# A change to a kernel

A Trainium2 kernel in raw Bass. Each change is traced through the code before it is run; then its result is given, and at the end why.

## The inputs

From the reference program:

~~~python
D_MODEL = 1024
BATCH = 1
SEQ = 256
DEPTH = 2
GRID_W = 64
CTX_LEN = 256
N_EVEN = (DEPTH + 1) // 2
N_ODD = DEPTH // 2
H_A = 4
DK_A = 128
DV_A = 128
H_B = 4
DK_B = 64
DV_B = 128
CONV_W = 3
CHUNK = 32
MIX_W = H_A * DV_A + H_B * DV_B
N_HEADS_C = 8
N_KV_C = 2
GROUP_C = N_HEADS_C // N_KV_C
HEAD_DIM = 128
AXIS_DIM = HEAD_DIM // 2
Q_BLOCK = 128
ROPE_THETA = 10000.0
D_QKV_C = (N_HEADS_C + 2 * N_KV_C) * HEAD_DIM
D_FF = ((8 * D_MODEL // 3 + 255) // 256) * 256
AB_SPLIT = (H_A * DK_A, H_A * DV_A, H_A * DV_A, H_A * DK_A, H_A * DK_A,
            2 * H_B * DK_B, H_B * DV_B, H_B * DV_B, 4 * H_B)
D_AB_IN = sum(AB_SPLIT)
CHUNK_2 = 64
N_MIXERS = 2
N_CONV_LAYERS = (DEPTH + 1) // 2
N_GDN_LAYERS = DEPTH // 2
CONV_WIDTH = 3
GDN_HEADS = 8
GDN_HEAD_DIM = D_MODEL // GDN_HEADS
GDN_QK_DIM = GDN_HEADS * GDN_HEAD_DIM
GDN_V_DIM = GDN_HEADS * GDN_HEAD_DIM
GDN_CONV_WIDTH = 4
GDN_IN_DIM = 2 * GDN_QK_DIM + 2 * GDN_V_DIM + 2 * GDN_HEADS
N_GROUPS = 8
TOP_K = 2
def setup_inputs(seed=0):
    out = dict(first_inputs(seed))
    for name, value in second_inputs(seed + 1).items():
        if name != "x":
            out[name + "_2"] = value
    return out
def setup_inputs(seed=0):
    import zlib
    import numpy as np
    out = dict(_drawn_inputs(seed))
    spreads = {}
    factors = {'hgrn_lb': 3.114,
     'ab_out_g': 4.707,
     'attn_qk_g': 8.0,
     'gdn_norm_w_2': 32.196,
     'moe_group_b_2': 4.625,
     'moe_expert_b_2': 13.532}
    for name, (base, spread) in spreads.items():
        noise = np.random.default_rng([zlib.crc32(name.encode()), seed]).standard_normal(out[name].shape)
        drawn = base * np.exp(spread * noise) if base else spread * noise
        out[name] = __import__('jax').numpy.asarray(drawn.astype(out[name].dtype))
    for name, factor in factors.items():
        out[name] = (out[name] * factor).astype(out[name].dtype)
    return out
~~~

## The kernel

This version passes the check below. Parts that the changes do not touch are left out, as marked.

~~~python
from contextlib import ExitStack
import numpy as np
import concourse.bass as bass
from concourse import mybir
F32 = mybir.dt.float32
ALU = mybir.AluOpType
ACT = mybir.ActivationFunctionType
AX_X = mybir.AxisListType.X
P = 128
D = 1024
KC = D // P
SEQ = 256
NT = 2 * SEQ
# ... lines 14 to 16 left out
SLOTS = 6
# ... lines 18 to 28 left out
ROWS = 36
# ... lines 30 to 61 left out
class Counts:
# ... lines 63 to 65 left out
        self.tp = 0
# ... lines 67 to 71 left out
    def slots(self, n):
        at = [(self.pos + i) % SLOTS for i in range(n)]
        self.pos += n
        return at
# ... lines 76 to 80 left out
def build(nc, I, out):
    ctx = ExitStack()
    with ctx:
# ... lines 84 to 86 left out
        def sem(name):
            if name not in made:
                made[name] = ctx.enter_context(nc.semaphore(name))
            return made[name]
        ps = ctx.enter_context(nc.psum_tensor("ps", [P, 8, 512], F32))
# ... lines 92 to 94 left out
        hT = sb("hT", [P, KC, NT])
# ... lines 96 to 101 left out
        ident = sb("ident", [P, P])
        s_le_t = sb("s_le_t", [P, P])
        s_ge_t = sb("s_ge_t", [P, P])
# ... lines 105 to 112 left out
        cond = sb("cond", [P, 3, KC])
# ... lines 114 to 116 left out
        ARENA = 23330
        arena = sb("arena", [P, ARENA])
        class Area:
            def __init__(self, at=0):
                self.at = at
            def __call__(self, *shape, parts=P):
                n = int(np.prod(shape))
                v = arena[0:parts, self.at:self.at + n]
                self.at += n
                assert self.at <= ARENA, self.at
# ... lines 127 to 133 left out
        A = Area()
        v_tok = A(4, 4, 129)
        gate = A(4, D)
        o = A(4, D)
        hg_at = A.at
        hg_q0 = A(2, NT)
        hg_z0 = A(2, 2, NT)
# ... lines 141 to 147 left out
        w_gates = A(KC, 2, ROWS)
        gate_bias = A(2)
        w_conv = A(4, 3)
        colsT = A(2, 4, ROWS)
        tmp_at = A.at
        T1, T2, E1, E2, E3, E4 = (A(2, NT) for _ in range(6))
        chunk_masks = A(2, P)
        chunk_starts = A(NT)
        lat_scale, lat_shift = (v.rearrange("p a b -> p (a b)") for v in (T1, T2))
        A = Area(hg_at)
        rows_a, rows_b, rows_c, rows_d, rows_e, rows_f = (A(NT, parts=ROWS) for _ in range(6))
        out_g = hg_q0.rearrange("p a b -> p (a b)")
        qk = o[:, :, 512:1024]
        ml_v = h.rearrange("p b (s e) -> p (b s) e", s=2)
# ... lines 162 to 168 stand in the diff
        sig = A(2, EH)
        swish = A(2, EH)
        hid = A(2, 2, EH)
        hidT = A(2, 2, 2 * P)
        moe_gates = A(2, N_EXPERTS + 2)
# ... lines 174 to 193 left out
        A = Area()
# ... lines 195 to 200 left out
        kT = A(2, NT)
        prob = A(2, NT)
# ... lines 203 to 208 left out
        A = Area()
# ... lines 210 to 213 left out
        A = Area()
# ... lines 215 to 248 left out
        mod_dram = nc.dram_tensor("mod_dram", [6, 6 * D], F32).ap()
        slot_filled = [sem(f"slot_filled_{s}") for s in range(2 * SLOTS + 1)]
        block_done, gu_evacuated = sem("block_done"), sem("gu_evacuated")
        tp_full, tp_evacuated = sem("tp_full"), sem("tp_evacuated")
# ... lines 253 to 276 left out
        ROW = {"l0": 0, "l0c": 1, "l1": 2, "l1c": 3, "b0": 4, "b1": 5}
# ... lines 278 to 288 left out
        STRIPS, STRIP = 4, 128
        GROUP = STRIPS * STRIP
        GROUPS_PER_LAYER = 6 * D // GROUP
        ADA_B = (2, 2, 2, 2, 2, 1, 1, 1)
        FIRST_GROUPS = 4
        ADA_BEFORE_B = FIRST_GROUPS + 7 + 24
        N_ADA = ADA_BEFORE_B + sum(ADA_B)
        assert N_ADA == GROUPS_PER_LAYER * len(ADA)
        group_rows = junk[:, 0:4 * STRIP].rearrange("p (b c) -> p b c", b=4)
# ... lines 298 to 326 left out
            return pairs
        PAIRS = pairs_by_release()
        SPREAD_BANK = [{1: 2, 0: 4}, {1: 6, 0: 0}]
        FIRST_BANK = (0, 1, 6, 7)
        def spread_view(v, r):
# ... lines 332 to 337 stand in the diff
            return name, j, (0 if len(rows) == 2 else 2), len(rows), rows[0], GROUP * i
        def ada_rows_through(g):
            return sum(ada_group_of(i)[3] for i in range(g % 4, g + 1, 4))
        def ada_stores_through(g):
            return sum(ada_group_of(i)[3] for i in range(FIRST_GROUPS, g + 1))
        def row_all(ap1d):
            return ap1d.rearrange("(o n) -> o n", o=1).broadcast_to([P, ap1d.shape[0]])
        block = ctx.enter_context(nc.Block())
        @block.sync
        def _(sp):
# ... lines 348 to 351 left out
            def sp_loop(count):
                if count > 0:
                    with sp.Fori(0, count) as r:
# ... lines 355 to 359 left out
            def fill(s, src, free=None):
                free = free_at[s] if free is None else free
# ... lines 362 to 386 left out
            def ada_groups(count):
                for _ in range(count):
                    name, j, _, _, _, col = ada_group_of(ada_next[0])
                    ada_next[0] += 1
                    s = n.two_slots(PAIRS)
                    fill_two(s, I[name][j][:, col:col + GROUP])
                    ada_free[s] = ada_free[s + 1] = ada_next[0]
# ... lines 394 to 406 left out
            def mlp(count, units_of):
# ... lines 408 to 412 left out
                pairs = (count - 2) // 2
# ... lines 414 to 419 left out
                rest = [units_of(i) for i in range(2 + 2 * pairs, count)]
                total = count
# ... lines 422 to 555 left out
        def _(pool):
# ... lines 557 to 567 left out
            def pre():
# ... lines 569 to 571 left out
                row = mod_dram[ROW[which]]
                load(v_scale[:, :], row_all(row[(3 * half + 1) * D:(3 * half + 2) * D]), sem("vectors_loaded"))
                load(v_shift[:, :], row_all(row[3 * half * D:(3 * half + 1) * D]), sem("vectors_loaded"))
# ... lines 575 to 578 left out
            def post():
# ... lines 580 to 583 left out
                row = mod_dram[ROW[which]]
                load(v_gate[:, :], row_all(row[(3 * half + 2) * D:(3 * half + 3) * D]), sem("vectors_loaded"))
# ... lines 586 to 588 left out
            for i, c in enumerate((I["c"][0], I["c_ctx"], I["c_2"][0])):
                load(cond[:, i, :], c.rearrange("(p k) -> p k", k=KC), sem("cond_loaded"))
            for dst, src in ((ident, "ident"), (s_le_t, "s_le_t"), (s_ge_t, "s_ge_t")):
                load(dst[:, :], I[src], constants_loaded)
            def group_bias(g):
                name, j, _, m_, _, col = ada_group_of(g)
# ... lines 595 to 598 left out
            def group_store(g):
                _, _, _, m_, row, col = ada_group_of(g)
                pool.wait_ge(sem("ada_rows_ready"), g + 1)
# ... lines 602 to 621 left out
            for d in range(2):
                for part in range(2):
                    at = 4 * (2 * d + part)
# ... lines 625 to 712 left out
        def _(pe):
# ... lines 714 to 754 left out
            def transposes(srcs, parts=P):
                i = n.tp
                if i >= 2:
                    pe.wait_ge(tp_evacuated, i - 1)
# ... lines 759 to 770 left out
            def norm_tiles(tiles, between=None):
                for i, _ in enumerate(tiles):
                    if i == 1 and between is not None:
                        between()
                    norm_turned()
            def mixer_half(slots, i, half, at):
                return products(ps[:, 2 * (i % 2) + half, :], lambda k: hT[:, k, at:at + P], slots[2 * half:2 * half + 2])
            def mixer_out(tiles, col0, begun=None):
# ... lines 779 to 781 left out
                pe.wait_ge(tp_evacuated, n.tp)
                if begun is not None:
                    pe.matmul(ps[:, 4, 0:1], ident[:, :], ident[:, 0:1], start=True, stop=True).then_inc(begun, 1)
# ... lines 785 to 792 left out
            def mlp(total, col0, last=True, lead=False):
# ... lines 794 to 803 left out
                def turn(i_par, gu_wait, tp_wait):
                    pe.wait_ge(gu_evacuated, gu_wait)
                    pe.wait_ge(tp_evacuated, tp_wait)
                    for j in range(2):
                        for t in range(2):
                            m = pe.transpose(ps[:, 6 + (tp0 + i_par) % 2, j * EH + t * P:j * EH + (t + 1) * P],
                                             hid[:, i_par, t, j::2], ident[:, :])
                    m.then_inc(tp_full, 1)
                def down(i_par, tp_wait, fill_wait, first=False):
                    s = 3 * i_par + 2
                    pe.wait_ge(slot_filled[s], fill_wait(s))
                    pe.wait_ge(tp_evacuated, tp_wait)
# ... lines 816 to 824 left out
                for t in range(2):
                    if lead:
                        norm_turned()
                        pe.wait_ge(tp_evacuated, n.tp)
# ... lines 829 to 852 left out
                n.gu += 2 * total
                n.tp += total
                n.block += 3 * total
                n.pos = 3 * total
# ... lines 857 to 873 stand in the diff
            fills = []
            def fill_bank(f, s, count):
                i = len(fills)
                assert FILLS[i] == f, (FILLS[i], f)
                if i >= 2:
                    pe.wait_ge(*fills[i - 2])
                fills.append((s, count))
# ... lines 881 to 907 left out
            def conditioning():
                g = ada_next[0]
                ada_groups(1, fill_bank(("ada", g), sem("ada_rows_ready"), g + 1))
            def gate_rows(part):
                bank = fill_bank(("rows", part), sem("ml_gates_read"), part + 1)
                for k in range(KC):
                    m = pe.matmul(ps[0:ROWS, bank, :], w_gates[:, k, part, :], hT[:, k, :], start=k == 0, stop=k == KC - 1)
                m.then_inc(sem("ml_gates"), 1)
            for g in range(2):
                ada_groups(1, FIRST_BANK[g])
            pe.wait_ge(constants_loaded, 48)
            for g in range(4):
                if g < 2:
                    ada_groups(1, FIRST_BANK[g + 2])
                v, half = divmod(g, 2)
                pe.wait_ge(sem("ada_rows_ready"), g + 1)
                for r in (1, 0):
                    for u in range(STRIPS):
                        one = ident[:, 32 * u + r:32 * u + r + 1].broadcast_to([P, P])
                        m = pe.matmul(ps[:, SPREAD_BANK[v][r] + half, STRIP * u:STRIP * (u + 1)], one, group_rows[:, g, :],
# ... lines 928 to 930 left out
            for t in range(4):
# ... lines 932 to 934 left out
                if t >= 2:
                    pe.wait_ge(tp_evacuated, n.tp)
# ... lines 937 to 940 left out
                pe.wait_ge(tp_evacuated, n.tp)
# ... lines 942 to 956 left out
            for i in range(8):
                hd, d = divmod(i, 2)
# ... lines 959 to 963 left out
                for t in range(4):
                    c = slice(t * P, (t + 1) * P)
                    m = pe.matmul(ps[:, 4, c], E2[:, d, c], E1[:, d, c], start=True, stop=True)
                m.then_inc(sem("hg_scores"), 1)
                pe.wait_ge(tp_evacuated, n.tp)
                for t in range(4):
                    m = pe.transpose(ps[:, 7, t * P:(t + 1) * P], E4[:, d, t * P:(t + 1) * P], ident[:, :])
# ... lines 971 to 988 left out
                pe.wait_ge(tp_evacuated, n.tp)
# ... lines 990 to 993 left out
                for c in range(NSC):
                    t, q = c // 4, 32 * (c % 4)
                    m = pe.matmul(ps[:, c % 4, t * P:(t + 1) * P],
                                  T2[q:q + 32, d, t * P:(t + 1) * P], v_tok[q:q + 32, t, hd, 0:P],
# ... lines 998 to 1017 left out
                for t in range(4):
                    c0 = ps[:, 4, t * P:(t + 1) * P]
                    m = pe.matmul(c0, T1[:, d, t * P:(t + 1) * P], v_tok[:, t, hd, 0:P],
# ... lines 1021 to 1036 left out
            assert len(fills) == len(FILLS) and n.block == S1_BLOCKS
            pe.wait_ge(gu_evacuated, n.gu)
            pe.wait_ge(sem("ada_rows_ready"), ada_next[0])
            pe.wait_ge(sem("ml_rows"), 1)
            for src in (rows_e, rows_f):
# ... lines 1042 to 1069 stand in the diff
                        seg, own = divmod(ti, 2)
                        keys = [s for s in range(2 * seg, 2 * seg + 2) if (s <= ti if d == 0 else s >= ti)]
# ... lines 1072 to 1078 stand in the diff
            pe.wait_ge(sem("ada_rows_ready"), ada_next[0])
            n.align()
            def mixed_tiles(src, tiles):
                for t in tiles:
                    n.h += 1
# ... lines 1084 to 1094 left out
            def mixed_out(t, half):
                if half == 0:
                    pe.wait_ge(tp_evacuated, mixed_turned[t])
# ... lines 1098 to 1120 left out
            for t in (0, 1, 2, 3):
                norm_turned()
                pe.wait_ge(tp_evacuated, n.tp)
# ... lines 1124 to 1138 left out
            pe.wait_ge(tp_evacuated, n.tp)
# ... lines 1140 to 1145 left out
            def scores(i):
                t, hd = divmod(i, 8)
# ... lines 1148 to 1151 left out
            def weighted(i):
                t, hd = divmod(i, 8)
                pe.wait_ge(tp_evacuated, prob_turned[i])
                for s in range(4):
                    m = pe.matmul(ps[:, 2 * t + hd // 4, (hd % 4) * P:(hd % 4 + 1) * P], av[:, s, hd // 4, :], probT[:, i % 2, s, :],
                                  start=s == 0, stop=s == 3)
                m.then_inc(sem("at_out"), 1)
            scores(0)
            scores(1)
            for i in range(N_AT):
# ... lines 1162 to 1167 left out
                if i == 6:
                    pe.wait_ge(tp_evacuated, q1_turned)
# ... lines 1170 to 1190 left out
            pe.wait_ge(tp_evacuated, n.tp)
# ... lines 1192 to 1215 left out
            def shared_down(i, tp0):
                s = 3 * i + 2
                filled(s)
                pe.wait_ge(tp_evacuated, tp0 + i + 1)
# ... lines 1220 to 1226 left out
            def moe(l):
                norm_tiles(LAT, open_sums)
                pe.wait_ge(tp_evacuated, n.tp)
# ... lines 1230 to 1259 left out
                pe.wait_ge(tp_evacuated, n.tp)
# ... lines 1261 to 1264 left out
                def one_round(c, parity, landed, last=False):
# ... lines 1266 to 1287 left out
                    pe.transpose(ps[:, 7, P:2 * P], sel_gated[:, 1, :], ident[:, :]).then_inc(S("sel_turned"), 1)
# ... lines 1289 to 1332 left out
            pe.wait_ge(tp_evacuated, n.tp)
# ... lines 1334 to 1404 left out
            pe.wait_ge(tp_evacuated, n.tp)
# ... lines 1406 to 1412 left out
            pe.wait_ge(tp_evacuated, n.tp)
# ... lines 1414 to 1460 left out
            pe.wait_ge(tp_evacuated, n.tp)
            pe.wait_ge(x_updated, n.x)
            for t in range(2):
                if t == 1:
                    mixed_tiles(g_o, (1,))
                    pe.wait_ge(tp_evacuated, n.tp)
                    pe.matmul(ps[:, 4, 0:1], ident[:, :], ident[:, 0:1], start=True, stop=True).then_inc(sem("arena_passed_on"), 1)
# ... lines 1468 to 1474 left out
        def _(act):
# ... lines 1476 to 1505 left out
            def update_tile(i, complete):
# ... lines 1507 to 1512 left out
                tell(nc.scalar.activation(ys[:, 1:2], ys[:, 0:1], ACT.Sqrt, bias=eps_t[:, :]), sem("y_rms_ready"))
# ... lines 1514 to 1530 left out
            def mlp(total, last=True, ahead=None, updated=True):
# ... lines 1532 to 1536 left out
                def turn(i_par, full):
                    act.wait_ge(tp_full, full)
                    nc.scalar.copy(hidT[:, i_par, :, :], ps[:, 6 + (tp0 + i_par) % 2, :].rearrange("p (a b) -> p a b", a=2)) \
                        .then_inc(tp_evacuated, 1)
# ... lines 1541 to 1572 left out
            tell(nc.scalar.activation(cond_sig[:, :, :], cond[:, :, :], ACT.Sigmoid), sem("cond_sig_ready"))
            act.wait_ge(sem("mean_square"), 1)
            tell(nc.scalar.activation(stat[:, 1, 0:4], stat[:, 0, 0:4], ACT.Sqrt, scale=1.0 / D, bias=eps_t[:, :]), sem("rms_ready"))
            act.wait_ge(sem("vectors_spread"), 2)
            nc.scalar.copy(v_shift[:, :], spread_view(0, 1)).then_inc(sem("spread_read"), 1)
            nc.scalar.copy(lat_shift, spread_view(0, 0)).then_inc(sem("spread_read"), 1)
# ... lines 1579 to 1587 left out
            def sigmoids(i):
                hd, d = divmod(i, 2)
# ... lines 1590 to 1592 left out
                tell(nc.scalar.activation(hg_z[hd][d], hg_z[hd][d], ACT.Sigmoid, scale=-1.0), sem("hg_sig"))
            def decays(i):
# ... lines 1595 to 1599 left out
                tell(nc.scalar.activation(E1[:, d, :], E4[:, d, :], ACT.Exp), sem("act_step"))
                tell(nc.scalar.activation(E2[:, d, :], E4[:, d, :], ACT.Exp, scale=-1.0), sem("act_step"))
                tell(nc.scalar.activation(E3[:, d, :], T2[:, d, :], ACT.Exp), sem("act_step"))
                tell(nc.scalar.activation(E4[:, d, :], T1[:, d, :], ACT.Exp), sem("hg_exp"))
            def hg_block(j):
                part, hd = divmod(j - 6, 2)
                dst = hg_q[2 + hd] if part == 0 else hg_z[2 + hd][part - 1]
                nc.scalar.copy(dst, block(("hg", j))).then_inc(gu_evacuated, 1)
            def ml_v_block(t):
                nc.scalar.copy(ml_v[:, t, :], block(("ml_v", t))).then_inc(gu_evacuated, 1)
# ... lines 1610 to 1613 left out
            tell(nc.scalar.activation(lbs[:, 0:3, :, :], lbs[:, 0:3, :, :], ACT.Exp), sem("lb_exp"))
# ... lines 1615 to 1622 left out
            for i in range(8):
# ... lines 1624 to 1630 left out
                tell(nc.scalar.copy(T2[:, i % 2, :], ps[:, 7, :]), tp_evacuated)
# ... lines 1632 to 1652 left out
                elif i == 4:
                    act.wait_ge(sem("exp_input"), 2)
                    tell(nc.scalar.activation(rows_c, rows_c, ACT.Exp, scale=-1.0), sem("act_step"))
                    tell(nc.scalar.activation(rows_c, rows_c, ACT.Ln, bias=1.0), sem("ml_log"))
                elif i == 5:
                    ml_v_block(0)
                    act.wait_ge(sem("ml_m"), 1)
                    tell(nc.scalar.activation(rows_b, rows_b, ACT.Exp, scale=-1.0), sem("ml_em"))
# ... lines 1661 to 1663 left out
            act.wait_ge(gu_evacuated, n.gu)
            act.wait_ge(sem("hg_out"), 8)
            for t in range(4):
                nc.scalar.copy(v_tok[:, t, :, 0:P], ml_v[:, t, :].rearrange("p (h e) -> p h e", h=4)).then_inc(sem("ml_v_ready"), 1)
            for i in range(2):
# ... lines 1669 to 1681 stand in the diff
            mixed_tiles(range(4), 0)
            act.wait_ge(sem("mod_stored"), 16 * ada_stores_through(N_ADA - 1))
            b1 = n.block
            n.block += 4
            nc.scalar.preload_act_table(ACT.Sqrt)
# ... lines 1687 to 1700 left out
            def qkv_block(j, dst):
                act.wait_ge(block_done, b_y + j + 1)
                act.wait_ge(gu_evacuated, g0 + j)
                nc.scalar.copy(dst, ps[:, 4 + (g0 + j) % 2, :]).then_inc(gu_evacuated, 1)
# ... lines 1705 to 1737 left out
            nc.scalar.preload_act_table(ACT.Exp)
            def exp_of(i):
                act.wait_ge(sem("at_max"), i + 1)
                tell(nc.scalar.activation(prob[:, i % 2, :], ps[:, 4 + i % 2, :], ACT.Exp, scale=float(P) ** -0.5,
                                          bias=smax[:, i % 2, 1:2], accum_out=smax[:, i % 2, 2:3]), sem("at_exp"))
# ... lines 1743 to 1759 left out
            def moe(l):
# ... lines 1761 to 1770 left out
                def shared_turned(i):
                    act.wait_ge(tp_full, tp0 + i + 1)
                    nc.scalar.copy(hidT[:, i, :, :], ps[:, 6 + (tp0 + i) % 2, :].rearrange("p (a b) -> p a b", a=2)) \
                        .then_inc(tp_evacuated, 1)
                shared_sigmoid(0, b0 + 1)
                shared_sigmoid(1, b0 + 2)
                for t in range(2):
                    act.wait_ge(sem("rt_shifted"), 2 * l + t + 1)
                    tell(nc.scalar.activation(rt1[:, t, 0:N_GROUPS], rt1[:, t, 0:N_GROUPS], ACT.Exp, accum_out=rt1[:, t, 8:9]), sem("act_step"))
                    tell(nc.scalar.activation(rt1[:, t, 9:10], rt1[:, t, 9:10], ACT.Exp), sem("rt_exp"))
# ... lines 1781 to 1794 left out
                def one_round(c):
                    act.wait_ge(S("gathered"), c + 1)
                    nc.scalar.copy(x_slots[:, 0:4, :], ps[:, 4, :].rearrange("p (a b) -> p a b", a=4)).then_inc(S("x_slots_lo"), 1)
# ... lines 1798 to 1800 left out
                    nc.scalar.copy(q_hidT, ps[:, 7, SEQ:512].rearrange("p (a b) -> p a b", a=2)).then_inc(S("quad_hidT"), 1)
                    act.wait_ge(S("sel_turned"), c + 1)
                    nc.scalar.copy(sel_T, ps[:, 7, 0:SEQ]).then_inc(S("sel_T_ready"), 1)
                    act.wait_ge(S("quad_down"), c + 1)
                    nc.scalar.copy(z_slots[:, 0:512], ps[:, 4, :]).then_inc(S("z_lo"), 1)
# ... lines 1806 to 1820 left out
            def squared(i):
                part, t = divmod(i, 2)
# ... lines 1823 to 1826 left out
            for c in range(24):
# ... lines 1828 to 1833 left out
                if c == 4:
                    act.wait_ge(sem("gd_ba_read"), 1)
                    tell(nc.scalar.activation(g_t[:, 1, :], g_t[:, 1, :], ACT.Sigmoid), sem("act_step"))
                    tell(nc.scalar.activation(g_t[:, 3, :], g_t[:, 3, :], ACT.Exp, scale=-1.0), sem("act_step"))
                    tell(nc.scalar.activation(g_t[:, 3, :], g_t[:, 3, :], ACT.Ln, bias=1.0), sem("act_step"))
                    tell(nc.scalar.activation(gdn_vec[:, 2, :], gdn_vec[:, 0, :], ACT.Exp), sem("gd_act"))
# ... lines 1840 to 1846 left out
            tell(nc.scalar.activation(g_t[:, 6:8, :], g_t[:, 4:6, :], ACT.Exp), sem("gd_exp"))
            for s in range(4):
                act.wait_ge(sem("gd_gap"), s + 1)
                tell(nc.scalar.activation(LM[s], LM[s], ACT.Exp), sem("gd_dec"))
# ... lines 1851 to 1865 left out
            for lvl in range(1, LEVELS):
                for s in range(4):
                    act.wait_ge(sem("gd_t"), t_done(lvl, s))
                    tell(nc.scalar.copy(TT[s], quarter(ps[:, 2 * s, :])), sem("gd_t_read"))
                for s in range(4 if lvl >= 2 else 0):
                    act.wait_ge(sem("gd_t"), t_done(lvl, s) + 4)
                    tell(nc.scalar.copy(DT_[s], quarter(ps[:, 2 * s + 1, :])), sem("gd_t_read"))
            def taken(dst, bank, count, done):
                act.wait_ge(*count)
# ... lines 1875 to 1892 left out
        def _(dve):
# ... lines 1894 to 1898 left out
            def do(ins):
                tell(ins, step)
# ... lines 1901 to 1907 left out
            def squares(t):
# ... lines 1909 to 1911 left out
                do(V.tensor_tensor_reduce(out=h[:, b, :], in0=x_sb[:, t, :], in1=x_sb[:, t, :], scale=1.0 / D,
# ... lines 1913 to 1951 left out
            def dve_loop(count):
                if count > 0:
                    with dve.Fori(0, count) as r:
                        yield r
            def mlp(total, tiles, last=True, ahead=None):
# ... lines 1957 to 1970 left out
                if ahead is not None:
# ... lines 1972 to 1981 left out
                if ahead is not None:
# ... lines 1983 to 1988 left out
            do(V.memset(junk[:, :], 0.0))
            for b in FIRST_BANK:
                do(V.memset(ps[:, b, :], 0.0))
            tell(V.memset(zero_t[:, :], 0.0), sem("zero_ready"))
# ... lines 1993 to 2008 stand in the diff
                                          scalar=0.0, op0=ALU.mult, op1=ALU.add, accum_out=stat[:, 0, t:t + 1]))
            tell(V.tensor_copy(note[:, :], eps_t[0:1, :]), sem("mean_square"))
            dve.wait_ge(sem("rms_ready"), 1)
            do(V.reciprocal(stat[:, 2, 0:4], stat[:, 1, 0:4]))
            n.normed = 1
            for g in range(4):
                ada_rows(1, FIRST_BANK[g])
# ... lines 2016 to 2020 left out
            for t in range(4):
# ... lines 2022 to 2024 left out
                scale, shift = (v_scale[:, :], v_shift[:, :]) if t < 2 else (lat_scale, lat_shift)
                do(V.scalar_tensor_tensor(out=h[:, b, :], in0=x_sb[:, t, :], scalar=stat[:, 2, t:t + 1], in1=scale,
# ... lines 2027 to 2031 left out
            do(V.memset(v_tok[:, :, :, 128:129], 1.0))
# ... lines 2033 to 2037 left out
            def conditioning(g):
                ada_rows(1, FILL_BANK[("ada", g)])
            def forget_gates(i):
                hd, d = divmod(i, 2)
# ... lines 2042 to 2045 left out
            def log_decays(i):
                d = i % 2
                dve.wait_ge(sem("hg_log"), i + 1)
                along = slice(None) if d == 0 else slice(None, None, -1)
# ... lines 2050 to 2052 left out
                do(V.tensor_tensor(E4[:, d, :].rearrange("p (c t) -> p c t", t=SCAN_CHUNK), bc,
                                   bc[:, :, mid:mid + 1].broadcast_to([P, NSC, SCAN_CHUNK]), ALU.subtract))
                tell(V.tensor_tensor(T1[:, d, :].rearrange("p (c t) -> p c t", t=SCAN_CHUNK),
                                     bc[:, :, last:last + 1].broadcast_to([P, NSC, SCAN_CHUNK]), bc, ALU.subtract),
                     sem("hg_d1"))
            def factors(i):
                hd, d = divmod(i, 2)
# ... lines 2060 to 2080 left out
            R = slice(0, ROWS)
# ... lines 2082 to 2088 left out
            def turned(dst, src):
                do(V.tensor_copy(dst[0:32, :], src[0:32, :]))
                do(V.tensor_copy(dst[32:ROWS, :].rearrange("p (s t) -> p s t", s=2),
                                 src[32:ROWS, :].rearrange("p (s t) -> p s t", s=2)[:, :, ::-1]))
            def rows_summed():
                dve.wait_ge(sem("ml_log"), 1)
                do(V.scalar_tensor_tensor(out=rows_b, in0=rows_b, scalar=0.0, in1=rows_c, op0=ALU.min, op1=ALU.subtract))
# ... lines 2096 to 2109 left out
            for t in range(4):
                src = block(("v", t))
                V.tensor_copy(v_tok[:, t, :, 0:P], src.rearrange("p (h e) -> p h e", h=4)).then_inc(gu_evacuated, 1)
# ... lines 2113 to 2129 left out
            for j in range(6):
                part, hh = divmod(j, 2)
                src = block(("hg", j))
                V.tensor_copy(hg_q[hh] if part == 0 else hg_z[hh][part - 1], src).then_inc(gu_evacuated, 1)
# ... lines 2134 to 2146 left out
            for i in range(8):
                hd, d = divmod(i, 2)
# ... lines 2149 to 2153 left out
                tell(V.tensor_tensor(at3, at3, chunk_masks[:, d:d + 1, :].broadcast_to([P, 4, P]), ALU.mult),
# ... lines 2155 to 2204 left out
            dve.wait_ge(tp_evacuated, n.tp)
            sq4 = h[:, 0, 0:512].rearrange("p (a e) -> p a e", a=4)
            def first_half_summed(t):
                do(V.tensor_tensor(h[:, 0, 0:512], o[:, t, 0:512], o[:, t, 0:512], ALU.mult))
                do(V.tensor_reduce(msum[:, 0, t, 0:4], sq4, AX_X, ALU.add))
                do(V.tensor_tensor(gate[:, t, :], gate[:, t, :], out_g, ALU.mult))
            def head_summed(hd):
# ... lines 2212 to 2236 stand in the diff
                    if i % 2 == 1:
# ... lines 2238 to 2243 stand in the diff
                        ins = V.tensor_copy(mden[:, 1, 2 * b:2 * b + 2], ps[:, 6 + b, P:258:129])
                        do(ins)
                    do(V.tensor_scalar(dn, mden[:, 1, :], -1.0, None, ALU.mult))
                    do(V.tensor_tensor(dn, dn, mden[:, 1, :], ALU.max))
                    do(V.tensor_tensor(dn, dn, colsT[:, 1, :, row], ALU.max))
                    do(V.reciprocal(dn, dn))
                    for ti in range(4):
                        src = ps[:, 6 + ti // 2, (ti % 2) * 129:(ti % 2) * 129 + 129]
                        dn = mden[:, 0, ti:ti + 1]
                        dst = o_ml[:, ti, hd * P:(hd + 1) * P]
# ... lines 2254 to 2258 left out
                        do(ins) if ti < 3 else tell(ins, sem("ml_out_read"))
            head_summed(MLSTM_HEADS - 1)
# ... lines 2261 to 2263 left out
            for t in range(4):
                for i, ot in enumerate((o[:, t, 0:512], o_ml[:, t, :])):
                    do(V.tensor_tensor(ot.rearrange("p (h e) -> p h e", h=4), ot.rearrange("p (h e) -> p h e", h=4),
                                       msum[:, 1, t, 4 * i:4 * i + 4].rearrange("p (h o) -> p h o", o=1).broadcast_to([P, 4, P]), ALU.mult))
                    at = gate[:, t, 512 * i:512 * i + 512]
                    ins = V.tensor_tensor(at, at, ot, ALU.mult)
# ... lines 2270 to 2288 left out
            def head_scaled(xin, heads, i):
# ... lines 2290 to 2292 left out
                do(V.tensor_tensor(xin, xin, st1.rearrange("p (h o) -> p h o", o=1).broadcast_to([P, heads, P]), ALU.mult))
            def head_gain(dst, xin, heads, which):
                return V.tensor_tensor(dst, xin, qk_g[:, which:which + 1, :].broadcast_to([P, heads, P]), ALU.mult)
            def rotated(dst, xin, heads, t, part):
                cs, sn = (rope[:, t, i, :].rearrange("p (o a e) -> p o a e", o=1, a=2).broadcast_to([P, heads, 2, 32]) for i in range(2))
# ... lines 2298 to 2300 left out
                mine, other = x4[:, :, :, part, :], x4[:, :, :, 1 - part, :]
                do(V.tensor_tensor(d4[:, :, :, part, :], mine, cs, ALU.mult))
                do(V.tensor_tensor(w, other, sn, ALU.mult))
                return V.tensor_tensor(d4[:, :, :, part, :], d4[:, :, :, part, :], w, ALU.subtract if part == 0 else ALU.add)
# ... lines 2305 to 2360 left out
            for b in range(2, 4):
                tell(V.tensor_copy(hT[:, 4 * b - 8:4 * b - 4, SEQ + P:NT], ps[:, b, :].rearrange("p (h t) -> p h t", h=4)), sem("at_outT"))
# ... lines 2363 to 2385 left out
            def choose(l, t):
# ... lines 2387 to 2403 left out
                tell(V.tensor_scalar(one[:, 0:8], gl, one[:, 11:12], None, ALU.subtract), sem("rt_shifted"))
# ... lines 2405 to 2495 left out
            dve.wait_ge(tp_evacuated, n.tp)
# ... lines 2497 to 2533 left out
            def sums_read():
# ... lines 2535 to 2537 left out
                tell(V.tensor_tensor(g_t[:, 5, :], g_t[:, 8, :], g_t[:, 4, :], ALU.subtract), sem("gd_exparg"))
# ... lines 2539 to 2542 left out
            def squares_summed(i):
                part, t = divmod(i, 2)
                dve.wait_ge(sem("gd_sq"), i + 1)
                tell(V.tensor_reduce(stat[:, 2 * t + part, :], g_squares[t].rearrange("p (a b) -> p a b", a=8), AX_X, ALU.add), sem("gd_ms"))
# ... lines 2547 to 2581 left out
            dve.wait_ge(tp_evacuated, n.tp)
# ... lines 2583 to 2595 left out
            def first_level(s, turned):
                tell(V.tensor_tensor(DT_[s], all4(ident[:, :]), LM[s], ALU.subtract), sem("gd_lm"))
                dve.wait_ge(sem("gd_t"), turned)
                tell(V.tensor_tensor(DD[s], all4(ident[:, :]), b4(2 * s), ALU.subtract), sem("gd_lm"))
# ... lines 2600 to 2612 left out
            for lvl in range(1, LEVELS):
                for pair in ((0, 1), (2, 3)):
# ... lines 2615 to 2618 left out
                    for s in pair:
                        dve.wait_ge(sem("gd_step"), step_done(lvl, s))
                        if lvl + 1 < LEVELS:
                            tell(V.tensor_tensor(DD[s], DD[s], b4(2 * s), ALU.subtract), sem("gd_lm"))
                        else:
                            tell(V.tensor_tensor(DT_[s], DT_[s], b4(2 * s + 1), ALU.subtract), sem("gd_inverse"))
# ... lines 2625 to 2627 left out
            for g in range(2):
                dve.wait_ge(sem("gd_u_read"), 2 * g + 3)
                dve.wait_ge(sem("gd_o"), 2 * g + 5)
                tell(V.tensor_tensor(TT[2 + g], TT[2 + g], b4(5 + 2 * g), ALU.subtract), sem("gd_vnew"))
# ... lines 2632 to 2675 left out
~~~

## The check

Each version is built for the chip and then run in the instruction-level simulator with its race detector on. The run must end, and the outputs must be finite and agree with the reference within bounds. A version can fail by a data race, a semaphore race, a deadlock, NaN or inf, wrong values, a read of memory that it has not written, or a refusal by the build. The simulator fills memory that was never written with NaN and refuses most reads of bytes that still belong to an earlier tile.

## Change 1, to the kernel above

~~~diff
--- before.py
+++ after.py
@@ -162,7 +162,8 @@
         g_sig = junk[:, 512:1024]
         A = Area(tmp_at)
         o_ml = A(4, NT)
-        p_sb = A(4, NT)
+        p_at = A.at
+        p_sb = A(2, 4, NT)
         mden = A(3, 4)
         msum = A(2, 4, 8)
         A = Area()
@@ -332,6 +333,11 @@
             return ps[:, SPREAD_BANK[v][r]:SPREAD_BANK[v][r] + 2, :].rearrange("p a b -> p (a b)")
         def fill_view(f):
             return ps[:, FILL_BANK[f], :]
+        def own_blocks(b):
+            at = p_at + b * 4 * NT
+            return arena[:, at:at + 4 * (NT + P)].rearrange("p (s n) -> p s n", s=4)[:, :, 0:P]
+        def seen_by(si, d):
+            return slice(si * P, NT) if d == 0 else slice(0 if si < 2 else SEQ, NT if si < 2 else (si + 1) * P)
         def ada_group_of(g):
             l, i = divmod(g, GROUPS_PER_LAYER)
             name, j, rows = ADA[l]
@@ -857,17 +863,17 @@
                 n.x += 2 if last else 0
             pe.wait_ge(sem("cond_ready"), 1)
             ada_next = [0]
-            def ada_groups(count, bank):
+            def ada_groups(count, bank=None):
                 for _ in range(count):
                     g = ada_next[0]
                     _, _, lo, m_, _, _ = ada_group_of(g)
                     ada_next[0] += 1
                     s = n.two_slots(PAIRS)
                     filled(s)
-                    part = slice(STRIP * (g % 2), STRIP * (g % 2) + STRIP)
+                    at, part = (bank, slice(STRIP * (g % 2), STRIP * (g % 2) + STRIP)) if bank is not None else (6 + g % 2, slice(512 - STRIP, 512))
                     for k in range(KC):
                         for u in range(STRIPS):
-                            m = pe.matmul(ps[32 * u:32 * u + m_, bank, part], cond[:, lo:lo + m_, k],
+                            m = pe.matmul(ps[32 * u:32 * u + m_, at, part], cond[:, lo:lo + m_, k],
                                           slot_two(s)[:, k, STRIP * u:STRIP * (u + 1)],
                                           start=k == 0, stop=k == KC - 1, skip_group_check=True)
                     m.then_inc(sem("ada_group_done"), 1)
@@ -1042,28 +1048,33 @@
                 transposes([src[:, t * P:(t + 1) * P] for t in range(4)])
             pe.wait_ge(sem("ml_qk"), 4)
             pe.wait_ge(sem("hg_out_read"), 8)
-            for hd in range(MLSTM_HEADS):
+            def head_scores(hd):
                 q0 = 64 * (hd % 2)
                 qh, kh = qk[q0:q0 + 64, hd // 2, :], qk[q0:q0 + 64, 2 + hd // 2, :]
-                if hd >= 1:
-                    pe.wait_ge(sem("ml_weights"), 8 * hd)
                 for si in range(4):
                     c0 = 0 if si < 2 else SEQ
                     m = pe.matmul(ps[:, si, c0:NT], kh[:, si * P:(si + 1) * P], qh[:, c0:NT], start=True, stop=True)
                 m.then_inc(sem("ml_scores"), 1)
+            def row_max(i):
+                row = 32 * (i % 2) + i // 2
+                pe.matmul(ps[:, 4 + i % 2, :], ident[0:ROWS, row:row + 1].broadcast_to([ROWS, P]), rows_d,
+                          start=True, stop=True).then_inc(sem("ml_max"), 1)
+            row_max(0)
+            row_max(1)
+            head_scores(0)
+            pe.wait_ge(tp_evacuated, n.tp)
+            for hd in range(MLSTM_HEADS):
                 for d in range(2):
                     i = 2 * hd + d
                     pe.wait_ge(sem("ada_rows_ready"), ada_next[0])
-                    if i >= 2:
-                        pe.wait_ge(sem("ml_weights"), 4 * (i - 1))
-                    row = 32 * d + hd
-                    pe.matmul(ps[:, 4 + d, :], ident[0:ROWS, row:row + 1].broadcast_to([ROWS, P]), rows_d,
-                              start=True, stop=True).then_inc(sem("ml_max"), 1)
-                    ada_groups(ADA_B[i], 5 - d)
+                    ada_groups(ADA_B[i])
                     if i == 0:
                         pe.wait_ge(sem("ml_v_ready"), 4)
-                    pe.wait_ge(sem("ml_weights"), 4 * (i + 1))
-                    pe.wait_ge(tp_evacuated, n.tp)
+                    pe.wait_ge(sem("ml_weights"), i + 1)
+                    if i + 2 < 2 * MLSTM_HEADS:
+                        row_max(i + 2)
+                    if d == 1 and hd + 1 < MLSTM_HEADS:
+                        head_scores(hd + 1)
                     if i >= 1:
                         pe.wait_ge(sem("ml_out_read"), i)
                     for ti in range(4):
@@ -1072,7 +1083,7 @@
                         keys = ([0, 1] if seg else []) + keys
                         for si in keys:
                             m = pe.matmul(ps[:, 6 + ti // 2, (ti % 2) * 129:(ti % 2) * 129 + 129],
-                                          p_sb[:, si, ti * P:(ti + 1) * P], v_tok[:, si, hd, :],
+                                          p_sb[:, d, si, ti * P:(ti + 1) * P], v_tok[:, si, hd, :],
                                           start=si == keys[0], stop=si == keys[-1])
                     m.then_inc(sem("ml_out"), 1)
             pe.wait_ge(sem("ml_out_read"), 8)
@@ -1669,13 +1680,20 @@
                 act.wait_ge(tp_full, n.tp + 1)
                 src = ps[:, 6 + n.tp % 2, :].rearrange("p (t c) -> p t c", t=4)[:, :, 0:ROWS]
                 n.tp += 1
-                tell(nc.scalar.copy(colsT[:, i, :, :], src), tp_evacuated)
+                tell(nc.scalar.activation(colsT[:, i, :, :], src, ACT.Copy, scale=-1.0 if i == 0 else 1.0), tp_evacuated)
             for i in range(8):
+                hd, d = divmod(i, 2)
+                row = 32 * d + hd
+                act.wait_ge(sem("ml_max"), i + 1)
+                if i >= 2:
+                    act.wait_ge(sem("ml_out"), i - 1)
                 for si in range(4):
-                    k = 4 * i + si
-                    act.wait_ge(sem("ml_gap"), k + 1)
-                    w = p_sb[:, si, (0 if si < 2 else SEQ):NT]
-                    tell(nc.scalar.activation(w, w, ACT.Exp, scale=-1.0), sem("ml_exp"))
+                    nc.scalar.activation(p_sb[:, d, si, seen_by(si, d)], ps[:, 4 + d, seen_by(si, d)], ACT.Relu,
+                                         bias=colsT[:, 0, si, row:row + 1]).then_inc(sem("ml_gap"), 1)
+                for si in range(4):
+                    act.wait_ge(sem("ml_gap"), 4 * i + si + 1)
+                    w = p_sb[:, d, si, seen_by(si, d)]
+                    nc.scalar.activation(w, w, ACT.Exp, scale=-1.0).then_inc(sem("ml_exp"), 1)
             nc.scalar.preload_act_table(ACT.Sqrt)
             act.wait_ge(sem("ab_ms"), 1)
             tell(nc.scalar.activation(msum[:, 0, :, :], msum[:, 0, :, :], ACT.Sqrt), sem("ab_rms"))
@@ -1993,16 +2011,16 @@
             dve.wait_ge(sem("cond_sig_ready"), 1)
             tell(V.tensor_tensor(cond[:, :, :], cond[:, :, :], cond_sig[:, :, :], ALU.mult), sem("cond_ready"))
             ada_next = [0]
-            def ada_rows(count, bank):
+            def ada_rows(count, bank=None):
                 g0 = ada_next[0]
                 ada_next[0] += count
                 dve.wait_ge(sem("ada_group_done"), g0 + count)
                 for g in range(g0, g0 + count):
                     m_ = ada_group_of(g)[3]
                     dve.wait_ge(sem(f"ada_bias_loaded_{g % 4}"), 16 * ada_rows_through(g))
-                    part = slice(STRIP * (g % 2), STRIP * (g % 2) + STRIP)
+                    where, part = (bank, slice(STRIP * (g % 2), STRIP * (g % 2) + STRIP)) if bank is not None else (6 + g % 2, slice(512 - STRIP, 512))
                     at = group_rows[0:96 + m_, g % 4, :]
-                    tell(V.tensor_tensor(at, at, ps[0:96 + m_, bank, part], ALU.add), sem("ada_rows_ready"))
+                    tell(V.tensor_tensor(at, at, ps[0:96 + m_, where, part], ALU.add), sem("ada_rows_ready"))
             dve.wait_ge(x_loaded, 32)
             for t in range(4):
                 do(V.tensor_tensor_reduce(out=h[:, 0, :], in0=x_sb[:, t, :], in1=x_sb[:, t, :], scale=1.0,
@@ -2212,25 +2230,22 @@
                 mine = o_ml[:, :, hd * P:(hd + 1) * P]
                 do(V.tensor_tensor(sq4, mine, mine, ALU.mult))
                 do(V.tensor_reduce(msum[:, 0, :, 4 + hd], sq4, AX_X, ALU.add))
+            def weighted(i):
+                hd, d = divmod(i, 2)
+                if d == 0:
+                    dve.wait_ge(sem("ml_scores"), hd + 1)
+                for si in range(4):
+                    dve.wait_ge(sem("ml_exp"), 4 * i + si + 1)
+                    w = p_sb[:, d, si, seen_by(si, d)]
+                    V.tensor_tensor(w, w, ps[:, si, seen_by(si, d)], ALU.mult).then_inc(sem("ml_scored"), 1)
+                dve.wait_ge(sem("ml_scored"), 4 * (i + 1))
+                mask = (s_le_t if d == 0 else s_ge_t)[:, :].rearrange("p (o n) -> p o n", o=1).broadcast_to([P, 4, P])
+                V.tensor_tensor(own_blocks(d), own_blocks(d), mask, ALU.mult).then_inc(sem("ml_weights"), 1)
+            weighted(0)
             for hd in range(MLSTM_HEADS):
-                dve.wait_ge(sem("ml_scores"), hd + 1)
                 for d in range(2):
                     i = 2 * hd + d
                     row = 32 * d + hd
-                    dve.wait_ge(sem("ml_max"), i + 1)
-                    if i >= 1:
-                        dve.wait_ge(sem("ml_out"), i)
-                    for si in range(4):
-                        c0 = 0 if si < 2 else SEQ
-                        V.tensor_scalar(p_sb[:, si, c0:NT], ps[:, 4 + d, c0:NT], colsT[:, 0, si, row:row + 1], 0.0,
-                                        ALU.subtract, ALU.max).then_inc(sem("ml_gap"), 1)
-                    for si in range(4):
-                        c0 = 0 if si < 2 else SEQ
-                        dve.wait_ge(sem("ml_exp"), 4 * i + si + 1)
-                        do(V.tensor_tensor(p_sb[:, si, c0:NT], p_sb[:, si, c0:NT], ps[:, si, c0:NT], ALU.mult))
-                        own = p_sb[:, si, si * P:(si + 1) * P]
-                        tell(V.tensor_tensor(own, own, (s_le_t if d == 0 else s_ge_t)[:, :], ALU.mult), sem("ml_weights"))
-                    ada_rows(ADA_B[i], 5 - d)
                     if i == 0:
                         dve.wait_ge(sem("ml_v_ready"), 4)
                         dve.wait_ge(sem("out_g_loaded"), 16)
@@ -2238,6 +2253,9 @@
                         first_half_summed(hd)
                     elif i >= 2:
                         head_summed(hd - 1)
+                    ada_rows(ADA_B[i])
+                    if i + 1 < 2 * MLSTM_HEADS:
+                        weighted(i + 1)
                     dve.wait_ge(sem("ml_out"), i + 1)
                     dn = mden[:, 0, :]
                     for b in range(2):
~~~

### Trace

1. The hunks, in order.
 - `p_sb = A(2, 4, NT)` adds a buffer per direction; `mden`, `msum` move up by 2048 columns.
 - New views `own_blocks` and `seen_by`.
 - PE `ada_groups` without a bank: bank `6 + g % 2`, columns 384:512.
 - PE head loop: `head_scores`, `row_max` (banks 4, 5) issued ahead; `ml_weights` counts one per i.
 - PE reads `p_sb[:, d, ...]`.
 - ACT: `colsT[:, 0]` negated; Relu from PSUM, then Exp.
 - DVE `ada_rows` without a bank reads banks 6 and 7, columns 384:512.
 - DVE: `weighted(i)` added with `ml_scored`; the old gap/exp block removed; `ada_rows(ADA_B[i])` moved later.

2. Space and aliasing. Relative to `tmp_at`, the temporaries T1 to E4 take 0:6144, `chunk_masks` 6144:6400 and `chunk_starts` 6400:6912, all inside ARENA. Now `o_ml` is 0:2048, `p_sb` 2048:6144, `mden` 6144:6156, `msum` 6156:6220, so it fits. `own_blocks(1)` slices to 2048 + 2048 + 2560 = 6656, below 6912. Does the larger `p_sb` overwrite E3 or E4 in use? ACT's first Relu waits `ml_max` 1, and `row_max(0)` stands after `pe.wait_ge(sem("hg_out_read"), 8)`, which follows the last HG result. The order closes it.

3. Views. In `own_blocks`, block s starts at 640s = 512s + 128s, exactly `p_sb[:, b, s, s*P]`; s = 3 ends at 2048. Right. `seen_by` for d = 0 gives 0:512, 128:512, 256:512, 384:512; for d = 1 it gives 0:512, 0:512, 256:384, 256:512. PE keys: d = 0, ti = 3 takes 0,1,2,3; d = 1, ti = 2 takes 0,1,2,3; d = 1, ti = 0 takes 0,1. Every tile read lies in its range: d = 1, si = 2 is read at ti = 2 only (256:384), and d = 0, si = 1 is not read at ti = 0. No unwritten read.

4. Values. The old gap was max(rowmax - cols, 0). The new one is Relu(rowmax + bias) with bias = -cols, from `scale=-1.0 if i == 0`. Exp keeps scale -1. The other printed use, `colsT[:, 1, :, row]`, keeps its sign. The results are equal. The Trainium skill on ScalarE allows a `[128,1]` pointer bias and a PSUM input. Same-engine Relu to Exp is guarded by `ml_gap` at 4i + si + 1; the DVE products before the mask by `ml_scored` at 4(i + 1).

5. Are the `p_sb` buffers and banks 0 to 5 reused too early? At i = 2 ACT waits `ml_out` 1, so PE has finished with buffer 0. `row_max(i + 2)` follows `ml_weights` i + 1, whose product waited all four `ml_exp`, after the Relu reads of that bank. `head_scores(1)` follows `ml_weights` 2, hence both directions' reads of banks 0 to 3. All ordered.

6. Could the lookahead deadlock? DVE at i = 1 runs `weighted(2)` before waiting for `ml_out` 2. It needs `ml_scores` 2, issued by PE at i = 1 after `ml_weights` 2, already given by `weighted(1)`; and `ml_exp` 12, which needs `ml_max` 3 (PE trip 0) and `ml_out` 1. At the last trip, i = 7, neither `row_max` nor `weighted` is issued ahead. PE's `ada_rows_ready` wait at i is met by DVE in trip i - 1 before its `ml_out` wait. No cycle.

7. Banks 6 and 7 now hold both the head outputs (columns 0:258) and the ada strips (384:512). Trip 0: `pe.wait_ge(tp_evacuated, n.tp)` precedes the loop, so the transposes are out. g = 35 and 36 go to banks 7 and 6, all four quadrants.

8. Trip 1 on PE. After trip 0's last output matmul gives `ml_out` = 1, PE waits `ada_rows_ready` at `ada_next[0]` = 37, then runs `ada_groups(2)` with g = 37 (bank 7) and g = 38 (bank 6). The wait `pe.wait_ge(sem("ml_out_read"), i)` stands after them. Meanwhile DVE in trip 0 did `ada_rows(2)` (reaching 37), `weighted(1)`, then `dve.wait_ge(sem("ml_out"), i + 1)`, and starts reading `ps[:, 6 + b, P:258:129]` and then `ps[:, 6 + ti // 2, ...]`. Does anything order these reads before g = 37 writes? `ada_rows_ready` 37 came before them; `ml_out_read` 1 comes after them but is awaited too late on PE. `filled(s)` waits for a weight load; the slot-release lines are partly left out, but the printed `ada_free` counts ada groups, not DVE's output reads. The accesses are unordered on all partitions of one bank.

9. Do disjoint columns save it? The Trainium skill on PSUM says that two engines on the same bank and quadrant collide even at disjoint columns, with an error and wrong reads. The old code put ada in bank `5 - d`, away from banks 6 and 7, and took it only when the previous row maximum there was used up.

10. The reverse direction has the same shape. DVE's `ada_rows(ADA_B[1])` of trip 1 reads banks 6 and 7 after `head_scaled`-free work such as `first_half_summed`, while PE after `ada_groups` waits only `ml_weights` 2 (given in DVE's trip 0 by `weighted(1)`) and `ml_out_read` 1 (end of DVE's trip 0). Neither follows trip 1's `ada_rows`, so the trip 1 output matmuls write bank 6 while DVE may read it.

11. Correction to step 10: the DVE work before `ada_rows` is `first_half_summed` and, from i = 2, `head_summed`; `head_scaled` plays no part. The finding stands. The accumulate bits are no second fault: each ada group finishes before the output groups in that bank start, and a start clears bits, not data.

12. Weighing: values, addresses, the new ACT operands and lookahead waits hold. Banks 6 and 7 are shared between PE writes and DVE reads with no order, twice per trip from trip 1 on. The forecast is a data race of the PSUM bank kind; the remaining doubt is whether the detector goes by bank or by bytes, since the columns are disjoint.

Verdict before the run: it fails with a data race (chance of passing: 30 in 100).

### Result

The version failed with a data race.

~~~text
PsumBankConflict: PSUM bank conflict (core 0): DVE READ(ps) and the earlier PE WRITE(ps) both use PSUM bank 7, partitions 0-31, and nothing orders them: the earlier instruction is PE instruction #1889 and engine DVE is only synchronized with PE instructions through #1878.
Prior Instruction I-3370 :  PE Matmult out=[dt.float32@ps_set+3713:[[4096, 128], [1, 129]]] in=[dt.float32@arena_set+1548:[[23330, 128], [1, 129]], dt.float32@arena_set+20318:[[23330, 128], [1, 128]]] start_tensor_calc=False stop_tensor_calc=True tile_size=(128, 128) tile_position=(0, 0)  update:S[ml_out]++1
Current Instruction I-10086 : DVE TensorTensor wait:S[ada_bias_loaded_3]>=240 out=[dt.float32@junk_set+384:[[1024, 97], [1, 128]]] in=[dt.float32@junk_set+384:[[1024, 97], [1, 128]], dt.float32@ps_set+3968:[[4096, 97], [1, 128]]] op=AluOpType.add  update:S[ada_rows_ready]++1
~~~

## Trying a fix

Step 10's direction, one trip earlier: 240 rows' bias count means g = 35, read by DVE at offset 3968 in bank 7 against trip 0's last output write at 3713. Step 8 holds the opposite direction. With all eight banks taken, PE needs both waits in time.

~~~diff
--- before.py
+++ after.py
@@ -1067,5 +1067,6 @@
                 for d in range(2):
                     i = 2 * hd + d
-                    pe.wait_ge(sem("ada_rows_ready"), ada_next[0])
+                    if i >= 1:
+                        pe.wait_ge(sem("ml_out_read"), i)
                     ada_groups(ADA_B[i])
                     if i == 0:
@@ -1076,6 +1077,5 @@
                     if d == 1 and hd + 1 < MLSTM_HEADS:
                         head_scores(hd + 1)
-                    if i >= 1:
-                        pe.wait_ge(sem("ml_out_read"), i)
+                    pe.wait_ge(sem("ada_rows_ready"), ada_next[0])
                     for ti in range(4):
                         seg, own = divmod(ti, 2)
~~~

`ml_out_read` i now precedes the strips, and `ada_rows_ready` for them precedes the outputs, so both directions in banks 6 and 7 are ordered. No cycle appears: DVE runs `ada_rows(ADA_B[i])` before it waits for `ml_out` i + 1, and `head_scores` stays before the new wait. The remaining risk is a hidden conflict of the enlarged `p_sb` or moved `msum` with left-out lines. Chance of passing: 77 in 100.

The patched version passed the check.

With both waits the race detector finds no race; the patched version was not run on a chip. No run tested the moved `ml_out_read` wait alone.

"240 rows' bias count" is wrong: 240 is 16 for each of 15 rows. "PE needs both waits" is one choice: `si` 2 and 3 fill only 256 columns each, so one bank could hold both.

The patch cures the fault, giving up the strips' overlap with the preceding output reads. `row_max(i + 2)` and `head_scores(hd + 1)` stand after the strips on PE, so they now follow those reads too.

## Why change 1 failed

The bank decides, not the column: the Trainium skill on PSUM states that TensorE writing and VectorE reading one bank and quadrant together raises an error and returns wrong data, even at disjoint columns. Before the change the strips in bank `5 - d` never met the head outputs in banks 6 and 7, so no wait between those two jobs was needed.

The trace in hindsight. Steps 8 to 10 decided it; step 10 has the reported kind of pair, but in trip 1.

Step 12 dates the fault too late: "twice per trip from trip 1 on". The output-write against strip-read pair already exists in trip 0; step 7 named g = 35 in bank 7 and did not follow it. Step 10's "`head_scaled`-free work" was corrected by step 11.

The doubt whether the detector goes by bank or by bytes is settled: by bank. The pair of step 8, strip write against DVE's output read, is also unordered by the printed waits of the failing code, but no run shows it; the patched version orders it by the earlier `ml_out_read` wait. Step 8 noted that slot-release lines are left out.

To carry over. When a change moves a side job into a PSUM bank that another job uses, check both directions between the engines by bank and quadrant, not by column. In a loop, start at the first trip, where waits guarded by `if i >= 1:` are absent.
